# A change to a kernel

A Trainium2 kernel in raw Bass. Each change is traced through the code before it is run; then its result is given, and at the end why.

## The inputs

From the reference program:

~~~python
D_MODEL = 1024
BATCH = 1
SEQ = 512
DEPTH = 2
CHUNK = 64
HEAD_DIM = 64
A_Q_HEADS = 8
A_KV_HEADS = 2
A_WINDOW_CHUNKS = 1
B_CHANNELS = 512
B_CONV = 3
C_HEADS = 8
C_BACK_CHUNKS = 8
C_REL_MAX = 256
C_REL_SIZE = CHUNK + C_REL_MAX
D_FF = 2816
FFN_CONV = 3
ROPE_THETA = 10000.0
EPS = 1e-6
NEG_INF = -1e30
N_BRANCHES = 3
A_Q = A_Q_HEADS * HEAD_DIM
A_KV = A_KV_HEADS * HEAD_DIM
C_W = C_HEADS * HEAD_DIM
SPLIT_SIZES = (A_Q, A_KV, A_KV, B_CHANNELS, B_CHANNELS, B_CHANNELS, C_W, C_W, C_W, N_BRANCHES * D_MODEL)
IN_COLS = A_Q + 2 * A_KV + 3 * B_CHANNELS + 3 * C_W + N_BRANCHES * D_MODEL
kernel_name = "chunk_causal_hybrid_gated_trunk"
_drawn_inputs = setup_inputs
def setup_inputs(seed: int = 0) -> dict:
    key = jax.random.key(seed)
    ks = jax.random.split(key, 16)
    f32 = jnp.float32
    def nrm(k, shape, scale):
        return jax.random.normal(k, shape, f32) * scale
    return {
        "x": nrm(ks[0], (BATCH, SEQ, D_MODEL), 1.0),
        "mix_norm_g": 1.0 + nrm(ks[1], (DEPTH, D_MODEL), 0.05),
        "w_in": nrm(ks[2], (DEPTH, D_MODEL, IN_COLS), D_MODEL ** -0.5),
        "attn_sinks": nrm(ks[3], (DEPTH, A_Q_HEADS), 1.0),
        "conv_b_w": nrm(ks[4], (DEPTH, B_CONV, B_CHANNELS), B_CONV ** -0.5),
        "rel_bias": nrm(ks[5], (DEPTH, C_HEADS, C_REL_SIZE), 0.2),
        "w_o_a": nrm(ks[6], (DEPTH, A_Q, D_MODEL), A_Q ** -0.5),
        "w_o_b": nrm(ks[7], (DEPTH, B_CHANNELS, D_MODEL), B_CHANNELS ** -0.5),
        "w_o_c": nrm(ks[8], (DEPTH, C_W, D_MODEL), C_W ** -0.5),
        "w_out": nrm(ks[9], (DEPTH, D_MODEL, D_MODEL), D_MODEL ** -0.5),
        "ffn_norm_g": 1.0 + nrm(ks[10], (DEPTH, D_MODEL), 0.05),
        "w_up": nrm(ks[11], (DEPTH, D_MODEL, 2 * D_FF), D_MODEL ** -0.5),
        "ffn_conv_w": nrm(ks[12], (DEPTH, FFN_CONV, 2 * D_FF), FFN_CONV ** -0.5),
        "w_down": nrm(ks[13], (DEPTH, D_FF, D_MODEL), D_FF ** -0.5),
        "final_norm_g": 1.0 + nrm(ks[14], (D_MODEL,), 0.05),
    }
def setup_inputs(seed=0):
    import zlib
    import numpy as np
    out = dict(_drawn_inputs(seed))
    spreads = {}
    factors = {'attn_sinks': 8.0, 'rel_bias': 3.185}
    for name, (base, spread) in spreads.items():
        noise = np.random.default_rng([zlib.crc32(name.encode()), seed]).standard_normal(out[name].shape)
        drawn = base * np.exp(spread * noise) if base else spread * noise
        out[name] = __import__('jax').numpy.asarray(drawn.astype(out[name].dtype))
    for name, factor in factors.items():
        out[name] = (out[name] * factor).astype(out[name].dtype)
    return out
~~~

## The kernel

This version passes the check below. Parts that the changes do not touch are left out, as marked.

~~~python
from contextlib import ExitStack
import numpy as np
import concourse.bass as bass
from concourse import mybir
F32 = mybir.dt.float32
F32R = mybir.dt.float32r
ALU = mybir.AluOpType
ACT = mybir.ActivationFunctionType
P = 128
D_MODEL = 1024
SEQ = 512
DEPTH = 2
CHUNK = 64
# ... lines 14 to 25 left out
NO_MAX_YET = 3e38
KT = D_MODEL // P
TT = SEQ // P
HALF = P // 2
PAIRS = 4
FF_T = D_FF // P
SCALE = HEAD_DIM ** -0.5
TILES = 8
U_A = 0
U_C = U_A + 6
U_B = U_C + 12
U_MERGE = U_B + 12
U_OUT = U_MERGE + 36
# ... lines 39 to 46 stand in the diff
O_OUT = U_MERGE + 3 * 2 * KT
O_UP = O_OUT + KT
O_DOWN = O_UP + 2 * FF_T
OUTS = O_DOWN + KT
A_START = U_C + 1
C_START = U_MERGE + 14
# ... lines 53 to 55 left out
REL_EXT = 2 * SEQ
class Tally:
    def __init__(self, sem, per_layer, credit=0):
        self.sem, self.per_layer, self.credit = sem, per_layer, credit
    def after(self, l, n):
        return l * self.per_layer + (n + (1 + self.credit))
def merge_group(u):
    g, part = divmod(u - U_MERGE, 3)
    return g // 4, g % 4, part
def unit_outs(u):
    if u < U_MERGE:
        return [u]
    g, part = divmod(u - U_MERGE, 3)
    first = U_MERGE + 4 * g
    return [[first], [first + 1], [first + 2, first + 3]][part]
def head_at(slot):
    for off, start in ((0, A_START), (8, C_START)):
        h = slot - start
# ... lines 74 to 79 stand in the diff
    return list(range(max(t - 1, 0), t + 1)) if off == 0 else list(range(t + 1))
def build_trunk(nc, xT, weights, g_first, params, rope, rel, outT):
    ctx = ExitStack()
    with ctx:
        def sb(name, shape, dt=F32):
            return ctx.enter_context(nc.sbuf_tensor(name, shape, dt))
        def sem(name):
            return ctx.enter_context(nc.semaphore(name))
        rel_ext_dram = nc.dram_tensor("rel_ext_dram", [DEPTH * C_HEADS, REL_EXT], F32, kind="Internal").ap()
        x = sb("x", [P, KT, SEQ])
        xg_hi = sb("xg_hi", [P, KT, SEQ], F32R)
        xg_lo = sb("xg_lo", [P, KT, SEQ], F32R)
        rnorm = sb("rnorm", [P, SEQ])
        sq_sum = sb("sq_sum", [P, SEQ])
        raw = sb("raw", [P, RAW_SLOTS, TILES * P])
        w_hi = sb("w_hi", [P, HI_SLOTS, TILES * P], F32R)
        w_lo = sb("w_lo", [P, LO_SLOTS, TILES * P], F32R)
# ... lines 97 to 102 stand in the diff
        minus_half = sb("minus_half", [P, TT])
        ms = sb("ms", [P, TT])
        r_tok = sb("r_tok", [P, TT])
        mask_a = sb("mask_a", [P, 2 * P])
        neg_max = sb("neg_max", [P, 16 * TT])
        denom = sb("denom", [P, 16 * TT])
        sink_e = sb("sink_e", [P, 8 * TT])
        tmp = [sb(f"tmp{i}", [P, SEQ + 2]) for i in range(4)]
        sb("zone", [P, 44 * SEQ])
        zone_at = nc.sbuf_base - 4 * 44 * SEQ
        sb("soft", [P, 1280 + TT * SEQ])
        soft_at = nc.sbuf_base - 4 * (1280 + TT * SEQ)
        def view(name, base, start, shape, dt=F32):
            return nc.alloc_sbuf_tensor_at(name, [P] + shape, dt, offset=base + 4 * start)
        T = SEQ
        qa = view("qa", zone_at, 0, [PAIRS, T])
        ka = view("ka", zone_at, 4 * T, [T])
        va = view("va", zone_at, 5 * T, [TT, P])
        rope_sb = view("rope_sb", zone_at, 6 * T, [2, T])
        merged = view("merged", zone_at, 0, [KT, T])
        qc = view("qc", zone_at, 8 * T, [PAIRS, T])
        kc = view("kc", zone_at, 12 * T, [PAIRS, T])
# ... lines 125 to 140 left out
        psum = ctx.enter_context(nc.psum_tensor("psum", [P, 8, SEQ], F32))
        raw_in = [sem(f"raw_in{i}") for i in range(RAW_SLOTS)]
        x_in = [sem(f"x_in{i}") for i in range(4)]
# ... lines 144 to 147 left out
        unit_steps = Tally(sem("unit_steps"), 2 * UNITS, 2 * HI_SLOTS)
        scores_done = Tally(sem("scores_done"), 16 * TT)
        probt_done = Tally(sem("probt_done"), 16 * TT)
# ... lines 151 to 154 left out
        hi_ready = Tally(sem("hi_ready"), UNITS - 1, -1)
        xhi_ready = Tally(sem("xhi_ready"), 2 * KT)
        sq_ready = Tally(sem("sq_ready"), 2 * KT, -KT)
        rnorm_ready = Tally(sem("rnorm_ready"), 2)
        rot_done = Tally(sem("rot_done"), 5)
# ... lines 160 to 165 stand in the diff
        o_hi_ready = Tally(sem("o_hi_ready"), 8)
        gate_ready = Tally(sem("gate_ready"), 3 * KT)
        mix_hi_ready = Tally(sem("mix_hi_ready"), KT)
        ff_act = Tally(sem("ff_act"), 4 * FF_T)
        evac = Tally(sem("evac"), OUTS, 4)
# ... lines 171 to 173 left out
        par_ready = Tally(sem("par_ready"), 1)
        nsink_ready = Tally(sem("nsink_ready"), 1)
# ... lines 176 to 181 stand in the diff
        prob_ready = Tally(sem("prob_ready"), 16 * TT)
        o_lo_ready = Tally(sem("o_lo_ready"), 8)
        merged_sum = Tally(sem("merged_sum"), 2 * KT)
        mix_lo_ready = Tally(sem("mix_lo_ready"), KT)
        ff_vec = Tally(sem("ff_vec"), 7 * FF_T)
        out_ready = sem("out_ready")
        first_squares = sem("first_squares")
# ... lines 189 to 194 stand in the diff
            return unit_steps.after(l, 2 * u + 1)
        def wait(eng, tally, l, n):
            eng.wait_ge(tally.sem, tally.after(l, n))
        def hi_wait(eng, l, u):
            if isinstance(u, int) and u == 0:
                wait(eng, hi0_ready, l, 0)
            else:
                wait(eng, hi_ready, l, u)
        block = ctx.enter_context(nc.Block())
        @block.sync
        def _(sp):
            def load_units(l, quad):
                for slot in range(RAW_SLOTS):
                    u = quad * RAW_SLOTS + slot
                    sp.wait_ge(lo_ready.sem, lo_ready.after(l, u - RAW_SLOTS))
                    sp.dma_start(raw[:, slot, :],
                                 weights[bass.ds(l * UNITS + u, 1)].rearrange("a p n -> p (a n)")
                                 ).then_inc(raw_in[slot], 16)
            def load_rope(l):
                sp.wait_ge(unit_steps.sem, unit_steps.after(l, -1))
                sp.dma_start(rope_sb[:], rope).then_inc(rope_in, 16)
            def load_bias(l):
                sp.wait_ge(rel_stored, 16)
                rows = bass.AP(tensor=rel_ext_dram.tensor, offset=0,
                               ap=[[C_HEADS * REL_EXT, DEPTH], [1, P], [REL_EXT, C_HEADS], [1, SEQ]])
                sp.dma_start(bias[:], rows[bass.ds(l, 1)].rearrange("a p h n -> (a p) h n")).then_inc(bias_in, 16)
            for i in range(4):
                sp.dma_start(x[:, 2 * i:2 * i + 2, :], xT.rearrange("(k p) t -> p k t", p=P)[:, 2 * i:2 * i + 2, :]
                             ).then_inc(x_in[i], 16)
            with sp.Fori(0, DEPTH) as l:
                load_units(l, 0)
                load_rope(l)
                with sp.Fori(1, U_B // RAW_SLOTS + 1) as q:
                    load_units(l, q)
                load_bias(l)
                with sp.Fori(U_B // RAW_SLOTS + 1, UNITS // RAW_SLOTS) as q:
                    load_units(l, q)
            for k in range(KT):
                sp.wait_ge(out_ready, k + 1)
                sp.dma_start(outT.rearrange("(k p) t -> p k t", p=P)[:, k, :],
                             x_out[:, k, :]).then_inc(out_stored, 16)
            sp.wait_ge(out_stored, 16 * KT)
        @block.gpsimd
        def _(pool):
            pool.sem_inc(lo_ready.sem, lo_ready.credit)
            nc.gpsimd.memset(ident[:], 0.0).then_inc(zeros_set, 1)
# ... lines 241 to 251 stand in the diff
                nc.gpsimd.tensor_tensor(w_hi[:, 0, :], raw[:, 0, :],
                                        ones[:, 0:1].to_broadcast([P, TILES * P]), ALU.mult).then_inc(hi0_ready.sem, 1)
            def row_factors(l, norm):
                wait(pool, ms_ready, l, norm)
                nc.gpsimd.tensor_tensor(r_tok[:], ms[:], minus_half[:], ALU.pow).then_inc(rtok_ready.sem, 1)
# ... lines 257 to 281 stand in the diff
                                         ).then_inc(xhi_ready.sem, 1)
                def square():
                    nc.scalar.activation(sq_sum[:] if k == 0 else tmp[k % 2][:, 2:], x[:, k, :], ACT.Square
# ... lines 285 to 287 left out
            def row_factor_out(l, norm):
                wait(act, rb_done, l, norm)
                nc.scalar.copy(rnorm[:], psum[:, RB_BANK, :]).then_inc(rnorm_ready.sem, 1)
            def rotate(l, u):
                wait(act, evac, l, u)
                for q in range(4):
# ... lines 294 to 300 stand in the diff
                off, h_s, h_t, h_v = stages
                if h_v is not None and h_v % 2:
                    pair = (off + h_v) // 2
                    hi = ya_hi if off == 0 else ybc_hi
                    wait(act, pv_done, l, off + h_v)
                    nc.scalar.copy(hi[:, h_v // 2, :], psum[:, O_BANK, :]).then_inc(o_hi_ready.sem, 1)
                for t in range(TT):
                    if h_t is not None:
                        n, kts = item(off, h_t, t), key_tiles(off, t)
                        wait(act, probt_done, l, n)
                        nc.scalar.copy(prob_t[:, kts[0]:kts[-1] + 1, t * P:(t + 1) * P],
                                       psum[:, PT_BANK + n % 2, 0:len(kts) * P].rearrange("p (k q) -> p k q", q=P)
                                       ).then_inc(probt_ready.sem, 1)
                    if h_s is not None:
                        n, width = item(off, h_s, t), len(key_tiles(off, t)) * P
# ... lines 316 to 319 left out
                        if off == 0:
                            head = h_s // 2 + 4 * (h_s % 2)
                            nc.scalar.activation(sink_e[:, n:n + 1], neg_sink[:, head:head + 1], ACT.Exp, scale=-1.0,
                                                 bias=neg_max[:, n:n + 1]).then_inc(sink_done.sem, 1)
            act.dma_start(g0[:], g_first).then_inc(g_in, 16)
            act.dma_start(rel_tab[0:DEPTH * C_HEADS, :], rel).then_inc(rel_in, 16)
            act.dma_start(par_all[:], params.rearrange("l p n -> p l n")).then_inc(par_in, 16)
            act.wait_ge(g_in, 16)
            for k in range(KT):
                act.wait_ge(x_in[k // 2], 16)
# ... lines 330 to 332 left out
            act.dma_start(rel_ext_dram, rel_ext[0:DEPTH * C_HEADS, :]).then_inc(rel_stored, 16)
            with act.Fori(0, DEPTH) as l:
# ... lines 335 to 341 stand in the diff
                        rotate(l, u)
                    if u == U_C + 0 or U_C + 9 <= u < U_C + 13:
                        m = 0 if u == U_C else u - (U_C + 9) + 1
                        wait(act, vt_done, l, m)
                        if m == 0:
                            nc.scalar.copy(va[:], psum[:, PT_BANK, :].rearrange("p (t f) -> p t f", f=P)
                                           ).then_inc(v_ready.sem, 1)
                        else:
                            nc.scalar.copy(vc[:, :, (m - 1) * P:m * P],
                                           psum[:, SCORE_BANK + m % 2, :].rearrange("p (t f) -> p t f", f=P)
                                           ).then_inc(v_ready.sem, 1)
                    if U_B <= u < U_MERGE:
# ... lines 354 to 359 left out
                        if part == 2:
                            wait(act, convb, l, 5 * c + 3)
                            nc.scalar.copy(ybc_hi[:, c, :], wide[2 + c % 2][:]).then_inc(yb_hi_ready.sem, 1)
                    if U_MERGE <= u < U_OUT:
                        br, mp, part = merge_group(u)
                        if part < 2:
                            wait(act, evac, l, unit_outs(u)[0])
                            nc.scalar.activation(tmp[2 + part][:, 2:], tmp[part][:, 2:], ACT.Tanh, scale=0.5
                                                 ).then_inc(gate_ready.sem, 1)
                        elif br == 2:
                            for m in (2 * mp, 2 * mp + 1):
                                wait(act, merged_sum, l, KT + m)
                                nc.scalar.activation(mix_hi[:, m, :], merged[:, m, :], ACT.Identity, scale=0.5
# ... lines 373 to 384 stand in the diff
                        nc.scalar.activation(wide[2 * b + j][:], tmp[2 * b + j][:, 2:], ACT.Identity,
                                             scale=par[:, bass.ds(i * 6 + (PCF + 3 * (FF_T * j + b) + 2), 1)]
# ... lines 387 to 390 left out
                    nc.scalar.copy(ff_hi[:, bass.ds(i * 2 + b, 1), :].rearrange("p a t -> p (a t)"), wide[4 + b][:]
# ... lines 392 to 394 left out
                with act.Fori(1, FF_T // 2) as i:
                    up_pair(i, 0)
# ... lines 397 to 403 stand in the diff
                            split_x(l + 1, 0, k, par[:, PGN + k:PGN + k + 1])
            row_factor_out(DEPTH, 0)
        @block.tensor
        def _(pe):
# ... lines 408 to 414 stand in the diff
                        gap(i // 3)
                    if before:
                        before(i)
                    w = w_hi[:, slot, i * P:(i + 1) * P]
                    nc.tensor.matmul(dst, w, a_hi, start=first, stop=False)
                    m = nc.tensor.matmul(dst, w, a_lo, start=False, stop=False)
                m.then_inc(unit_steps.sem, 1)
                if gap:
# ... lines 423 to 429 stand in the diff
            def x_waits(l, norm):
                def before(k):
                    wait(pe, xhi_ready, l, norm * KT + k)
                    wait(pe, xlo_ready, l, norm * KT + k)
                return before
            def sum_squares(l, norm):
                wait(pe, sum_step, l, (norm + 1) * (KT - 1) - 1)
                for t in range(TT):
                    m = nc.tensor.matmul(psum[:, MS_BANK, t:t + 1], sq_sum[:, t * P:(t + 1) * P], ones[:],
                                         start=True, stop=True)
                m.then_inc(sumsq_done.sem, 1)
            def spread_row_factors(l, norm):
                wait(pe, rtok_ready, l, norm)
                for t in range(TT):
                    m = nc.tensor.matmul(psum[:, RB_BANK, t * P:(t + 1) * P],
                                         r_tok[:, t:t + 1].to_broadcast([P, P]), ident[:], start=True, stop=True)
# ... lines 446 to 463 stand in the diff
                wait(pe, prob_ready, l, n)
# ... lines 465 to 468 left out
                for b in range(len(kts)):
                    m = nc.tensor.transpose(psum[:, PT_BANK + n % 2, b * P:(b + 1) * P],
                                            prob[t][:, b * P:(b + 1) * P], ident[:])
                m.then_inc(probt_done.sem, 1)
            def weighted_values(l, off, h):
                at = HALF * (h % 2)
                wait(pe, probt_ready, l, item(off, h, TT - 1))
                if h % 2 == 0 and (off or h):
                    wait(pe, o_lo_ready, l, (off + h) // 2 - 1)
                if off == 0:
                    for t in range(TT):
                        kts = key_tiles(off, t)
# ... lines 481 to 490 left out
            def transpose_values(l, m, u):
                wait(pe, evac, l, u)
# ... lines 493 to 499 left out
            def extra(l, u, gap):
                if (u, gap) == (0, 3):
                    sum_squares(l, 0)
                if (u, gap) == (1, 1):
                    spread_row_factors(l, 0)
                if (u, gap) == (U_C + 1, 0):
                    transpose_values(l, 0, U_C - 1)
                if U_C + 10 <= u < U_C + 14 and gap == 0:
                    transpose_values(l, u - (U_C + 10) + 1, u - 2)
                stages = head_at(u)
                if stages:
                    off, h_s, h_t, h_v = stages
                    if gap == 0 and h_v is not None:
                        weighted_values(l, off, h_v)
                    if h_t is not None:
                        transpose_probs(l, off, h_t, gap)
                    if h_s is not None:
                        scores(l, off, h_s, gap)
            with pe.Fori(0, DEPTH) as l:
                for u in range(U_OUT):
                    outs = unit_outs(u)
                    for o in outs:
                        pe.wait_ge(evac.sem, evac.after(l, o - (PROJ_BANKS if o >= PROJ_BANKS else PROJ_BANKS + 1)))
                    before = x_waits(l, 0) if u == 0 else None
                    if len(outs) == 1:
                        tiles = x_tiles(outs[0] % PROJ_BANKS)
                    else:
                        br, mp, _ = merge_group(u)
                        y_hi, y_lo = (ya_hi, ya_lo) if br == 1 else (ybc_hi, ybc_lo)
                        tiles = [(psum[:, o % PROJ_BANKS, :], y_hi[:, k, :], y_lo[:, k, :], k == 0, k == 3)
                                 for o in outs for k in range(4)]
                        if mp == 0:
                            if br == 0:
                                wait(pe, yb_hi_ready, l, 3)
                                wait(pe, convb, l, 19)
# ... lines 535 to 541 stand in the diff
                        pe.wait_ge(evac.sem, evac.after(l, O_OUT + j - 3 + i * 4))
                        tiles = [(psum[:, j, :], mix_hi[:, k, :], mix_lo[:, k, :], k == 0, k == KT - 1)
                                 for k in range(KT)]
# ... lines 545 to 551 stand in the diff
                        def norm_steps(gap, j=j):
                            if (j, gap) == (0, 3):
                                sum_squares(l, 1)
# ... lines 555 to 561 stand in the diff
                    up_units(i)
                for u in range(U_DOWN, UNITS):
                    tiles = []
                    for i in range(TILES):
                        m, k = divmod((u - U_DOWN) * TILES + i, FF_T)
                        if k == 0 or i == 0:
                            wait(pe, evac, l, O_DOWN + m - 4)
                        tiles.append((psum[:, m % 4, :], ff_hi[:, k, :], ff_lo[:, k, :], k == 0, k == FF_T - 1))
                    def ff_waits(i, u=u):
                        pair = (u - U_DOWN) * TILES + i
# ... lines 572 to 578 stand in the diff
        def _(dve):
            dve.sem_inc(evac.sem, evac.credit)
            nc.vector.memset(ones[:], 1.0)
            nc.vector.memset(minus_half[:], -0.5)
            for i in range(4):
                nc.vector.memset(tmp[i][:, 0:2], 0.0)
            for half, masked in ((0, (1, 0, 0, 1)), (1, (1, 1, 0, 0))):
                for chunk in range(4):
                    last = nc.vector.memset(mask_a[HALF * half:HALF * half + HALF, chunk * CHUNK:(chunk + 1) * CHUNK],
                                            MASKED if masked[chunk] else 0.0)
            last.then_inc(consts_set, 1)
            def unit_wait(l, u):
                dve.wait_ge(unit_steps.sem, unit_done(l, u))
            def scaled(dst, bank, factor=1.0):
                return nc.vector.scalar_tensor_tensor(dst, psum[:, bank, :], factor, rnorm[:], ALU.mult, ALU.mult)
            def add_square(l, norm, k, parity):
                wait(dve, sq_ready, l, norm * KT + k)
                nc.vector.tensor_tensor(sq_sum[:], sq_sum[:], tmp[parity][:, 2:], ALU.add).then_inc(sum_step.sem, 1)
            def lo_of_x(l, norm, k, gain):
                wait(dve, xhi_ready, l, norm * KT + k)
                nc.vector.scalar_tensor_tensor(xg_lo[:, k, :], x[:, k, :], gain, xg_hi[:, k, :].bitcast(F32),
                                               ALU.mult, ALU.subtract).then_inc(xlo_ready.sem, 1)
            def mean_square(l, norm):
                wait(dve, sumsq_done, l, norm)
                nc.vector.tensor_scalar(ms[:], psum[:, MS_BANK, 0:TT], 1.0 / D_MODEL, EPS, ALU.mult, ALU.add
                                        ).then_inc(ms_ready.sem, 1)
            def rope_out(l, u):
                dst = qa[:, u, :] if u < 4 else ka[:]
                wait(dve, evac, l, u)
                nc.vector.tensor_tensor(dst, wide[u % 2][:], rope_sb[:, 0, :], ALU.mult).then_inc(rope_mul.sem, 1)
# ... lines 609 to 612 left out
                nc.vector.tensor_tensor(dst, dst, wide[2 + u % 2][:], ALU.add).then_inc(qk_ready.sem, 1)
            def yb_lo(l, c):
                wait(dve, yb_hi_ready, l, c)
                nc.vector.tensor_tensor(ybc_lo[:, c, :], wide[2 + c % 2][:], ybc_hi[:, c, :].bitcast(F32),
                                        ALU.subtract).then_inc(convb.sem, 1)
            def mix_lo_part(l, m):
                wait(dve, mix_hi_ready, l, m)
                nc.vector.scalar_tensor_tensor(mix_lo[:, m, :], merged[:, m, :], 0.5, mix_hi[:, m, :].bitcast(F32),
                                               ALU.mult, ALU.subtract).then_inc(mix_lo_ready.sem, 1)
            def normalise(l, off, h, t):
                n, width = item(off, h, t), len(key_tiles(off, t)) * P
                wait(dve, exp_done, l, n)
                if off == 0:
                    wait(dve, sink_done, l, n)
                    nc.vector.tensor_tensor(denom[:, n:n + 1], denom[:, n:n + 1], sink_e[:, n:n + 1], ALU.add
                                            ).then_inc(denom_done.sem, 1)
                    wait(dve, denom_done, l, n)
                nc.vector.reciprocal(denom[:, n:n + 1], denom[:, n:n + 1]).then_inc(recip_done.sem, 1)
# ... lines 631 to 637 stand in the diff
                off, h_s, h_t, h_v = stages
                if h_v is not None and h_v % 2:
                    hi, lo = (ya_hi, ya_lo) if off == 0 else (ybc_hi, ybc_lo)
                    wait(dve, o_hi_ready, l, (off + h_v) // 2)
                    nc.vector.tensor_tensor(lo[:, h_v // 2, :], psum[:, O_BANK, :],
                                            hi[:, h_v // 2, :].bitcast(F32), ALU.subtract).then_inc(o_lo_ready.sem, 1)
                if h_s is not None:
                    for t in range(TT):
                        n, kts = item(off, h_s, t), key_tiles(off, t)
                        width = len(kts) * P
                        if off == 0:
                            head = h_s // 2 + 4 * (h_s % 2)
                            add = mask_a[:, 2 * P - width:]
# ... lines 651 to 653 left out
                        else:
                            add, start = bias[:, h_s, width - 1::-1], NO_MAX_YET
                        wait(dve, scores_done, l, n)
                        dve.sem_inc(scores_seen, 1)
                        nc.vector.tensor_tensor_reduce(
                            out=prob[t][:, 0:width], in0=psum[:, SCORE_BANK + n % 2, 0:width], in1=add,
                            scale=-1.0, scalar=start, op0=ALU.add, op1=ALU.min,
                            accum_out=neg_max[:, n:n + 1]).then_inc(logits_ready.sem, 1)
                        if t:
                            normalise(l, off, h_s, t - 1)
                    normalise(l, off, h_s, TT - 1)
            rows, near = DEPTH * C_HEADS, CHUNK
            far = REL_EXT - near - C_REL_SIZE
            dve.wait_ge(rel_in, 16)
            nc.vector.tensor_copy(rel_ext[0:rows, 0:near], rel_tab[0:rows, 0:1].to_broadcast([rows, near])
# ... lines 669 to 676 left out
            for k in range(KT):
                if k > 2:
                    dve.wait_ge(sum_step.sem, k - 2)
                nc.vector.tensor_tensor(sq_sum[:] if k == 0 else tmp[k % 2][:, 2:], x[:, k, :], x[:, k, :], ALU.mult
                                        ).then_inc(first_squares, 1)
                if k:
# ... lines 683 to 685 left out
                    nc.vector.tensor_tensor(sq_sum[:], sq_sum[:], tmp[k % 2][:, 2:], ALU.add).then_inc(sum_step.sem, 1)
            dve.wait_ge(par_in, 16)
            with dve.Fori(0, DEPTH) as l:
# ... lines 689 to 694 left out
                for u in range(U_OUT):
                    outs = unit_outs(u)
# ... lines 697 to 702 left out
                    if u < 5:
                        scaled(wide[u % 2][:], banks[0], SCALE if u < 4 else 1.0).then_inc(evac.sem, 1)
                        if u:
                            rope_out(l, u - 1)
                    elif u == 5:
                        scaled(tmp[u % 2][:, 2:], banks[0]).then_inc(evac.sem, 1)
                        rope_out(l, 4)
                    elif u < U_C + 4:
                        scaled(qc[:, u - U_C, :], banks[0], SCALE).then_inc(evac.sem, 1)
                    elif u < U_C + 8:
                        scaled(kc[:, u - U_C - 4, :], banks[0]).then_inc(evac.sem, 1)
                    elif u < U_B:
                        scaled(tmp[u % 2][:, 2:], banks[0]).then_inc(evac.sem, 1)
                    elif u < U_MERGE:
                        c, part = divmod(u - U_B, 3)
                        y = wide[2 + c % 2]
                        scaled(wide[(0, 1, 4)[part]][:], banks[0]).then_inc(evac.sem, 1)
                        if part == 0 and c:
                            yb_lo(l, c - 1)
                        if part == 1:
                            wait(dve, evac, l, u)
                            nc.vector.tensor_tensor(tmp[c % 2][:, 2:], wide[0][:], wide[1][:], ALU.mult
                                                    ).then_inc(convb.sem, 1)
                        if part == 2:
                            wait(dve, tapb_done, l, c)
                            for tap in (1, 0):
                                nc.vector.scalar_tensor_tensor(
                                    y[:], tmp[c % 2][:, tap:tap + SEQ], par[:, PCB + 3 * c + tap:PCB + 3 * c + tap + 1],
                                    y[:], ALU.mult, ALU.add).then_inc(convb.sem, 1)
                                wait(dve, convb, l, 5 * c + 2 - tap)
                            wait(dve, evac, l, u)
                            nc.vector.tensor_tensor(y[:], y[:], wide[4][:], ALU.mult).then_inc(convb.sem, 1)
                    else:
                        br, mp, part = merge_group(u)
                        if part < 2:
                            if br == 2 or (br, mp > 0) == (1, True):
                                wait(dve, merged_sum, l, (br - 1) * KT + 2 * mp - 2 + part)
                            scaled(tmp[part][:, 2:], banks[0]).then_inc(evac.sem, 1)
                            if u == U_MERGE:
                                yb_lo(l, 3)
                            if br == 2 and part == 0 and mp:
                                mix_lo_part(l, 2 * mp - 2)
                                mix_lo_part(l, 2 * mp - 1)
                        else:
                            for b, m in enumerate((2 * mp, 2 * mp + 1)):
                                wait(dve, gate_ready, l, br * KT + m)
                                dst = merged[:, m, :] if br == 0 else tmp[b][:, 2:]
                                nc.vector.scalar_tensor_tensor(dst, tmp[2 + b][:, 2:], 1.0, psum[:, banks[b], :],
                                                               ALU.add, ALU.mult).then_inc(evac.sem, 1)
                            for b, m in enumerate((2 * mp, 2 * mp + 1) if br else ()):
                                wait(dve, evac, l, outs[b])
                                nc.vector.tensor_tensor(merged[:, m, :], merged[:, m, :], tmp[b][:, 2:], ALU.add
                                                        ).then_inc(merged_sum.sem, 1)
                            if br == 2 and mp == 3:
                                mix_lo_part(l, 6)
                                mix_lo_part(l, 7)
                    if u == U_MERGE:
                        dve.wait_ge(bias_in, l * 16 + 16)
                        nc.vector.memset(bias[0:HALF, :, 0:CHUNK], MASKED).then_inc(bias_masked, 1)
                        dve.wait_ge(bias_masked, l + 1)
                    softmax_stage(l, u + 1)
                def residual(bank, k):
                    nc.vector.tensor_tensor(x[:, k, :], x[:, k, :], psum[:, bank, :], ALU.add).then_inc(evac.sem, 1)
                for k in range(KT):
                    unit_wait(l, U_OUT + k)
                    residual(k % 4, k)
# ... lines 769 to 774 left out
                def up_pair(i, b, first=False):
                    g_in_, v_in_, yg, yv, th = tmp[2 * b], tmp[2 * b + 1], wide[2 * b], wide[2 * b + 1], wide[4 + b]
                    for j in range(2):
                        unit_wait(l, i * 4 + (U_UP + 2 * b + j))
                        if first and j == 0:
                            wait(dve, rnorm_ready, l, 1)
                        scaled(tmp[2 * b + j][:, 2:], 2 * b + j).then_inc(evac.sem, 1)
                    for tap in (1, 0):
                        for j, (src, y) in enumerate(((g_in_, yg), (v_in_, yv))):
                            if tap == 1:
                                wait(dve, ff_act, l, 4 * b + j + i * 8)
                                wait(dve, evac, l, O_UP + 2 * b + j + i * 4)
                            else:
                                wait(dve, ff_vec, l, 7 * b + j + i * 14)
                            nc.vector.scalar_tensor_tensor(
                                y[:], src[:, tap:tap + SEQ], par[:, bass.ds(i * 6 + (PCF + 3 * (FF_T * j + b) + tap), 1)],
                                y[:], ALU.mult, ALU.add).then_inc(ff_vec.sem, 1)
                    wait(dve, ff_act, l, 4 * b + 2 + i * 8)
                    wait(dve, ff_vec, l, 7 * b + 3 + i * 14)
                    nc.vector.scalar_tensor_tensor(th[:], th[:], 1.0, yg[:], ALU.add, ALU.mult).then_inc(ff_vec.sem, 1)
# ... lines 795 to 798 left out
                    at = bass.ds(i * 2 + b, 1)
                    nc.vector.tensor_tensor(ff_lo[:, at, :].rearrange("p a t -> p (a t)"), th[:],
                                            ff_hi[:, at, :].rearrange("p a t -> p (a t)").bitcast(F32),
                                            ALU.subtract).then_inc(ff_vec.sem, 1)
# ... lines 803 to 807 left out
                for k in range(KT):
                    unit_wait(l, U_DOWN + (k * FF_T + FF_T - 1) // TILES)
                    residual(k % 4, k)
                    def add():
# ... lines 812 to 825 left out
def _units(w_in, w_o_a, w_o_b, w_o_c, w_out, w_up, w_down):
# ... lines 827 to 829 left out
    for l in range(DEPTH):
# ... lines 831 to 835 left out
        at = np.cumsum([0, 512, 128, 128, 512, 512, 512, 512, 512, 512])
# ... lines 837 to 839 left out
        tiles = []
# ... lines 841 to 893 left out
~~~

## The check

Each version is built for the chip and then run in the instruction-level simulator with its race detector on. The run must end, and the outputs must be finite and agree with the reference within bounds. A version can fail by a data race, a semaphore race, a deadlock, NaN or inf, wrong values, a read of memory that it has not written, or a refusal by the build. The simulator fills memory that was never written with NaN and refuses most reads of bytes that still belong to an earlier tile.

## Change 1, to the kernel above

~~~diff
--- before.py
+++ after.py
@@ -39,8 +39,8 @@
 U_UP = U_OUT + KT
 U_DOWN = U_UP + 2 * FF_T
 UNITS = U_DOWN + FF_T * KT // TILES
-assert UNITS % 4 == 0 and U_UP % 2 == 0 and (U_UP + 4) % 4 == (U_UP % 4)
-RAW_SLOTS, HI_SLOTS, LO_SLOTS = 4, 4, 2
+assert UNITS % 4 == 0 and U_OUT % 2 == 0 and U_UP % 2 == 0
+RAW_SLOTS, HI_SLOTS, LO_SLOTS = 4, 2, 2
 PROJ_BANKS = 3
 SCORE_BANK, PT_BANK, O_BANK = 3, 5, 7
 MS_BANK, RB_BANK = 5, 6
@@ -74,6 +74,11 @@
         if 0 <= h < 8 + 2:
             return off, (h if h < 8 else None), (h - 1 if 0 <= h - 1 < 8 else None), (h - 2 if 0 <= h - 2 < 8 else None)
     return None
+def split_head(slot):
+    for off, start in ((0, A_START), (8, C_START)):
+        if 0 <= slot + 1 - start < 8:
+            return off, slot + 1 - start
+    return None
 def item(off, h, t):
     return (off + h) * TT + t
 def key_tiles(off, t):
@@ -97,6 +102,9 @@
         par_all = sb("par_all", [P, DEPTH, NPAR])
         par = sb("par", [P, NPAR])
         g0 = sb("g0", [P, KT])
+        q_split = sb("q_split", [P, 2, SEQ], F32R)
+        k_twice = sb("k_twice", [P, 2, SEQ], F32R)
+        k_lo = sb("k_lo", [P, SEQ], F32R)
         neg_sink = sb("neg_sink", [P, A_Q_HEADS])
         ident = sb("ident", [P, P])
         ones = sb("ones", [P, 1])
@@ -160,6 +168,7 @@
         v_ready = Tally(sem("v_ready"), 5)
         tapb_done = Tally(sem("tapb_done"), 4)
         yb_hi_ready = Tally(sem("yb_hi_ready"), 4)
+        qk_hi_ready = Tally(sem("qk_hi_ready"), 16)
         exp_done = Tally(sem("exp_done"), 16 * TT)
         sink_done = Tally(sem("sink_done"), 8 * TT)
         probt_ready = Tally(sem("probt_ready"), 16 * TT)
@@ -176,6 +185,7 @@
         rope_mul = Tally(sem("rope_mul"), 10)
         qk_ready = Tally(sem("qk_ready"), 5)
         convb = Tally(sem("convb"), 20)
+        qk_lo_ready = Tally(sem("qk_lo_ready"), 16)
         logits_ready = Tally(sem("logits_ready"), 16 * TT)
         denom_done = Tally(sem("denom_done"), 8 * TT)
         recip_done = Tally(sem("recip_done"), 16 * TT)
@@ -189,6 +199,10 @@
         hi0_ready = Tally(sem("hi0_ready"), 1)
         lo_ready = Tally(sem("lo_ready"), UNITS, RAW_SLOTS)
         rtok_ready = Tally(sem("rtok_ready"), 2)
+        def head_rows(off, h):
+            own, other = HALF * (h % 2), HALF * (1 - h % 2)
+            own, other = slice(own, own + HALF), slice(other, other + HALF)
+            return own, other, (qa if off == 0 else qc)[own, h // 2, :], ka[own, :] if off == 0 else kc[own, h // 2, :]
         def hi_used(l, u):
             return unit_steps.after(l, 2 * u)
         def unit_done(l, u):
@@ -241,11 +255,12 @@
             pool.wait_ge(zeros_set, 1)
             nc.gpsimd.affine_select(out=ident[:], in_=ident[:], compare_op=ALU.not_equal, fill=1.0, base=0,
                                     pattern=[[-1, P]], channel_multiplier=1).then_inc(ident_set, 1)
-            def lo_part(l, u, raw_slot, lo_slot):
+            def lo_part(l, u, raw_slot):
                 hi_wait(pool, l, u)
                 pool.wait_ge(unit_steps.sem, unit_done(l, u - LO_SLOTS))
-                nc.gpsimd.tensor_tensor(w_lo[:, lo_slot, :], raw[:, raw_slot, :],
-                                        w_hi[:, raw_slot, :].bitcast(F32), ALU.subtract).then_inc(lo_ready.sem, 1)
+                slot = raw_slot % 2
+                nc.gpsimd.tensor_tensor(w_lo[:, slot, :], raw[:, raw_slot, :],
+                                        w_hi[:, slot, :].bitcast(F32), ALU.subtract).then_inc(lo_ready.sem, 1)
             def first_hi_part(l):
                 pool.wait_ge(unit_steps.sem, hi_used(l, -HI_SLOTS))
                 pool.wait_ge(raw_in[0], l * (16 * (UNITS // RAW_SLOTS)) + 16)
@@ -257,25 +272,25 @@
             pool.wait_ge(consts_set, 1)
             with pool.Fori(0, DEPTH) as l:
                 first_hi_part(l)
-                lo_part(l, 0, 0, 0)
-                lo_part(l, 1, 1, 1)
+                lo_part(l, 0, 0)
+                lo_part(l, 1, 1)
                 row_factors(l, 0)
                 with pool.Fori(0, (U_UP - 2) // 4) as q:
                     for j in range(2, 6):
-                        lo_part(l, q * 4 + j, j % 4, j % 2)
-                lo_part(l, U_UP, U_UP % 4, 0)
-                lo_part(l, U_UP + 1, (U_UP + 1) % 4, 1)
+                        lo_part(l, q * 4 + j, j % 4)
+                lo_part(l, U_UP, U_UP % 4)
+                lo_part(l, U_UP + 1, (U_UP + 1) % 4)
                 row_factors(l, 1)
                 with pool.Fori((U_UP + 2) // 4, UNITS // 4) as q:
                     for j in range(4):
-                        lo_part(l, q * 4 + j, j, j % 2)
+                        lo_part(l, q * 4 + j, j)
             row_factors(DEPTH, 0)
         @block.scalar
         def _(act):
-            def hi_part(l, u, slot):
+            def hi_part(l, u, raw_slot):
                 act.wait_ge(unit_steps.sem, hi_used(l, u - HI_SLOTS))
-                act.wait_ge(raw_in[slot], l * (16 * (UNITS // 4)) + (u - slot) * 4 + 16)
-                nc.scalar.copy(w_hi[:, slot, :], raw[:, slot, :]).then_inc(hi_ready.sem, 1)
+                act.wait_ge(raw_in[raw_slot], l * (16 * (UNITS // 4)) + (u - raw_slot) * 4 + 16)
+                nc.scalar.copy(w_hi[:, raw_slot % 2, :], raw[:, raw_slot, :]).then_inc(hi_ready.sem, 1)
             def split_x(l, norm, k, gain):
                 def hi():
                     nc.scalar.activation(xg_hi[:, k, :], x[:, k, :], ACT.Identity, scale=gain
@@ -294,7 +309,24 @@
                     r = nc.scalar.copy(wide[2 + u % 2][32 * q:32 * q + 32, :],
                                        wide[u % 2][32 * (q ^ 1):32 * (q ^ 1) + 32, :])
                 r.then_inc(rot_done.sem, 1)
+            def split_qk_hi(l, slot):
+                if not split_head(slot):
+                    return
+                off, h = split_head(slot)
+                own, other, q, k = head_rows(off, h)
+                if h == 0:
+                    if off == 0:
+                        wait(act, qk_ready, l, 4)
+                    else:
+                        wait(act, evac, l, U_C + 7)
+                if off or h > 1:
+                    wait(act, scores_done, l, item(off, h, TT - 1) - 2 * TT)
+                if off or h < 2:
+                    nc.scalar.copy(k_twice[own, h % 2, :], k)
+                    nc.scalar.copy(k_twice[other, h % 2, :], k)
+                nc.scalar.copy(q_split[own, h % 2, :], q).then_inc(qk_hi_ready.sem, 1)
             def softmax_stage(l, slot):
+                split_qk_hi(l, slot)
                 stages = head_at(slot)
                 if not stages:
                     return
@@ -335,7 +367,7 @@
                 for u in range(1, HI_SLOTS):
                     hi_part(l, u, u)
                 for u in range(U_OUT):
-                    hi_part(l, u + HI_SLOTS, u % 4)
+                    hi_part(l, u + HI_SLOTS, (u + HI_SLOTS) % 4)
                     if u == 0:
                         row_factor_out(l, 0)
                     if u < 5:
@@ -373,12 +405,12 @@
                                                      ).then_inc(mix_hi_ready.sem, 1)
                     softmax_stage(l, u + 1)
                 for k in range(KT):
-                    hi_part(l, U_OUT + HI_SLOTS + k, (U_OUT + k) % 4)
+                    hi_part(l, U_OUT + HI_SLOTS + k, (U_OUT + HI_SLOTS + k) % 4)
                     wait(act, evac, l, O_OUT + k)
                     split_x(l, 1, k, par[:, PG2 + k:PG2 + k + 1])
                 def up_pair(i, b, first=False):
                     for j in range(2):
-                        hi_part(l, U_UP + HI_SLOTS + 2 * b + j + i * 4, (U_UP + 2 * b + j) % 4)
+                        hi_part(l, U_UP + HI_SLOTS + 2 * b + j + i * 4, (U_UP + HI_SLOTS + 2 * b + j) % 4)
                         if first and j == 0:
                             row_factor_out(l, 1)
                         wait(act, evac, l, O_UP + 2 * b + j + i * 4)
@@ -397,7 +429,7 @@
                     up_pair(i, 1)
                 for u in range(U_DOWN, UNITS):
                     if u + HI_SLOTS < UNITS:
-                        hi_part(l, u + HI_SLOTS, u % 4)
+                        hi_part(l, u + HI_SLOTS, (u + HI_SLOTS) % 4)
                     for k in range(KT):
                         if (k * FF_T + FF_T - 1) // TILES == u - U_DOWN:
                             wait(act, evac, l, O_DOWN + k)
@@ -408,7 +440,7 @@
             pe.sem_inc(unit_steps.sem, unit_steps.credit)
             pe.wait_ge(consts_set, 1)
             pe.wait_ge(ident_set, 1)
-            def weight_unit(l, u, slot, lo_slot, tiles, before=None, gap=None):
+            def weight_unit(l, u, slot, tiles, before=None, gap=None):
                 hi_wait(pe, l, u)
                 for i, (dst, a_hi, a_lo, first, _) in enumerate(tiles):
                     if gap and i in (0, 3, 6):
@@ -423,7 +455,7 @@
                     gap(3)
                 wait(pe, lo_ready, l, u)
                 for i, (dst, a_hi, _, _, last) in enumerate(tiles):
-                    m = nc.tensor.matmul(dst, w_lo[:, lo_slot, i * P:(i + 1) * P], a_hi, start=False, stop=last)
+                    m = nc.tensor.matmul(dst, w_lo[:, slot, i * P:(i + 1) * P], a_hi, start=False, stop=last)
                 m.then_inc(unit_steps.sem, 1)
             def x_tiles(bank):
                 return [(psum[:, bank, :], xg_hi[:, k, :], xg_lo[:, k, :], k == 0, k == KT - 1) for k in range(KT)]
@@ -446,18 +478,17 @@
                 m.then_inc(rb_done.sem, 1)
             def scores(l, off, h, t):
                 n, kts = item(off, h, t), key_tiles(off, t)
-                j, at = h // 2, HALF * (h % 2)
-                q = (qa if off == 0 else qc)[at:at + HALF, j, t * P:(t + 1) * P]
-                keys = slice(kts[0] * P, (kts[-1] + 1) * P)
-                k = ka[at:at + HALF, keys] if off == 0 else kc[at:at + HALF, j, keys]
-                if h == 0 and t == 0:
-                    if off == 0:
-                        wait(pe, qk_ready, l, 4)
-                    else:
+                keys, queries = slice(kts[0] * P, (kts[-1] + 1) * P), slice(t * P, (t + 1) * P)
+                own = head_rows(off, h)[0]
+                if t == 0:
+                    wait(pe, qk_lo_ready, l, off + h)
+                    if off and h == 0:
                         wait(pe, v_ready, l, 4)
                 if t >= 2 or h > 0:
                     wait(pe, logits_ready, l, n - 2)
-                m = nc.tensor.matmul(psum[:, SCORE_BANK + n % 2, 0:len(kts) * P], q, k, start=True, stop=True)
+                dst = psum[:, SCORE_BANK + n % 2, 0:len(kts) * P]
+                nc.tensor.matmul(dst, q_split[:, h % 2, queries], k_twice[:, h % 2, keys], start=True, stop=False)
+                m = nc.tensor.matmul(dst, q_split[own, h % 2, queries], k_lo[own, keys], start=False, stop=True)
                 m.then_inc(scores_done.sem, 1)
             def transpose_probs(l, off, h, t):
                 n, kts = item(off, h, t), key_tiles(off, t)
@@ -535,7 +566,7 @@
                             else:
                                 wait(pe, o_hi_ready, l, 3 if br == 1 else 7)
                                 wait(pe, o_lo_ready, l, 3 if br == 1 else 7)
-                    weight_unit(l, u, u % 4, u % 2, tiles, before, lambda gap, u=u: extra(l, u, gap))
+                    weight_unit(l, u, u % 2, tiles, before, lambda gap, u=u: extra(l, u, gap))
                 with pe.Fori(0, KT // 4) as i:
                     for j in range(4):
                         u = U_OUT + j
@@ -545,7 +576,7 @@
                         def mix_waits(k):
                             wait(pe, mix_hi_ready, l, k)
                             wait(pe, mix_lo_ready, l, k)
-                        weight_unit(l, i * 4 + u, u % 4, u % 2, tiles, mix_waits if j == 0 else None)
+                        weight_unit(l, i * 4 + u, u % 2, tiles, mix_waits if j == 0 else None)
                 def up_units(i, first=False):
                     for j in range(4):
                         u = U_UP + j
@@ -555,7 +586,7 @@
                             if (j, gap) == (1, 1):
                                 spread_row_factors(l, 1)
                         pe.wait_ge(evac.sem, evac.after(l, O_UP + j - 4 + i * 4))
-                        weight_unit(l, i * 4 + u, u % 4, u % 2, x_tiles(j),
+                        weight_unit(l, i * 4 + u, u % 2, x_tiles(j),
                                     x_waits(l, 1) if first and j == 0 else None, norm_steps if first else None)
                 up_units(0, first=True)
                 with pe.Fori(1, FF_T // 2) as i:
@@ -572,7 +603,7 @@
                         if pair < FF_T:
                             wait(pe, ff_act, l, 4 * pair + 3)
                             wait(pe, ff_vec, l, 7 * pair + 6)
-                    weight_unit(l, u, u % 4, u % 2, tiles, ff_waits)
+                    weight_unit(l, u, u % 2, tiles, ff_waits)
             sum_squares(DEPTH, 0)
             spread_row_factors(DEPTH, 0)
         @block.vector
@@ -631,7 +662,18 @@
                 wait(dve, recip_done, l, n)
                 nc.vector.tensor_scalar(prob[t][:, 0:width], prob[t][:, 0:width], denom[:, n:n + 1], None, ALU.mult
                                         ).then_inc(prob_ready.sem, 1)
+            def split_qk_lo(l, slot):
+                if not split_head(slot):
+                    return
+                off, h = split_head(slot)
+                own, other, q, k = head_rows(off, h)
+                wait(dve, qk_hi_ready, l, off + h)
+                if off or h < 2:
+                    nc.vector.tensor_tensor(k_lo[own, :], k, k_twice[own, h % 2, :].bitcast(F32), ALU.subtract)
+                nc.vector.tensor_tensor(q_split[other, h % 2, :], q, q_split[own, h % 2, :].bitcast(F32), ALU.subtract
+                                        ).then_inc(qk_lo_ready.sem, 1)
             def softmax_stage(l, slot):
+                split_qk_lo(l, slot)
                 stages = head_at(slot)
                 if not stages:
                     return
~~~

### Trace

1. Hunks in order.
- Constants: `HI_SLOTS` goes from 4 to 2, the assert changes, and RAW and LO stay 4 and 2. This touches the `unit_steps` credit `2 * HI_SLOTS`, now 4.
- `split_head(slot)` is new: head `slot + 1 - start`, one slot ahead of the score stage.
- New SBUF buffers: `q_split` and `k_twice` [128, 2, 512] F32R, and `k_lo` [128, 512] F32R. `w_hi` shrinks to two slots.
- New tallies `qk_hi_ready` and `qk_lo_ready`, 16 per layer; `head_rows`.
- Pool: `lo_part` drops `lo_slot` and uses `raw_slot % 2` for both `w_lo` and `w_hi`.
- Act: `hi_part` writes `w_hi[:, raw_slot % 2, :]`; the callers pass `(u + HI_SLOTS) % 4`; `split_qk_hi` is added.
- PE: one `slot` serves hi and lo; `scores` becomes two matmuls in one bank; the direct `qk_ready` wait is removed.
- DVE: `split_qk_lo` is added before each softmax stage.

2. Constants. U_C = 6, U_B = 18, U_MERGE = 30, U_OUT = 66, U_UP = 74. With D_FF = 2816, FF_T = 22, so U_DOWN = 118 and UNITS = 118 + 176/8 = 140. 140 % 4 = 0, and 66 and 74 are even, so the assert holds. Slot numbers: unit u uses raw slot u % 4 and hi and lo slot u % 2. In the dynamic loops the step is 4, so parity stays fixed. In `hi_part`, `(u - raw_slot) * 4 + 16` for u = 6, slot 2 gives 32, the second load of that slot, which is right.

3. Space. `w_hi` loses 2 × 4096 = 8192 bytes per partition; the new buffers take 4096 + 4096 + 2048 = 10240. Net growth is 2048 bytes. The total is not formed here.

4. New score arithmetic. For even h, own is rows 0-63. `q_split` own holds q hi, other holds q lo, and `k_twice` holds k hi in both halves. The first matmul therefore gives q_hi·k_hi + q_lo·k_hi, and the second adds q_hi·k_lo. The first has start=True, the second start=False with the same columns, so it accumulates. For A heads h ≥ 2, the keys left by h % 2 are the same rows of `ka`, so skipping the copies is consistent.

5. Are all the score operands written before PE reads them? For h = 0 of A, Act and DVE run the split at u = 5 (slot 6). Act waits `qk_ready` for all five outputs; DVE's `rope_out(l, 4)` comes before its `softmax_stage` in the same trip. DVE waits `qk_hi_ready`, then increments `qk_lo_ready`; PE waits for it at unit 7, t = 0. The unsignalled copies precede the signalled one on the same queue, and the Trainium skill (PSUM page) describes ScalarE and VectorE queues as strict FIFO. Counts: heads 0 to 15 give l * 16 + off + h + 1. That matches.

6. Is reuse of `q_split`, `k_twice` and `k_lo` safe? At h = 2 Act waits `item(0, 2, 3) - 8 = 3`, the last score of head 0. At C head 0 the wait is item 35 - 8 = 27, A head 6 at t = 3, which is the last even head. DVE's overwrites follow Act's through `qk_hi_ready`. In layer 1 the `qk_ready` wait follows DVE's earlier `scores_done` waits. These reuses are closed.

7. Could the new waits form a cycle? Act at u = 7 waits for head 0's last score, in PE unit 7. That score needs `logits_ready` from DVE's slot-7 stage, whose exponentials Act issued at u = 6. Act also needs `hi_part(9)`, which waits only for the first step of unit 7. No cycle appears in the printed lines.

8. Now the smaller `w_hi` ring. A slot has two readers: PE's first pass over unit u, and Pool's `lo_part(u)`, which reads `w_hi[:, slot, :].bitcast(F32)`. Within a layer, the next writer of that slot is Act's `hi_part(u + 2)`. Its waits are `hi_used(l, u)` and `raw_in` for unit u + 2. Which of them covers Pool's read?
`hi_used(0, 0)` is 0 + 0 + 1 + 4 = 5. The credit gives 4, and the fifth increment is `m.then_inc(unit_steps.sem, 1)` after PE's hi loop of unit 0. PE's `wait(pe, lo_ready, l, u)` stands after that increment. So the value 5 says nothing about `lo_part(0)`.

9. Does `raw_in` close it? The load of unit v waits `lo_ready.after(l, v - RAW_SLOTS)`. In the old ring, `hi_part(u + 4)` waited for the load of u + 4, which waited for `lo_ready` of u, so Pool's read was ordered through the DMA. Now `hi_part(u + 2)` waits for the load of u + 2, which waited only for `lo_ready` of u - 2. For unit 2 at l = 0 the threshold is -2 + 1 + 4 = 3, already met by the credit of 4. The path is lost.

10. First trip by hand. Pool writes `w_hi[:, 0, :]`, increments `hi0_ready`, then issues `lo_part(0)`, reading slot 0. PE sees `hi0_ready`, runs its 16 matmuls of unit 0 with `w_hi` slot 0, and raises `unit_steps` to 5. Act at u = 0 runs `hi_part(0, 2, 2)`: `unit_steps` ≥ 5, `raw_in[2]` ≥ 16, then copies into `w_hi[:, 0, :]`. Between Pool's read and Act's write no printed semaphore stands. Lines before that loop are partly left out, but `hi_part` itself carries no `lo_ready` wait.

11. Does a middle trip have some indirect order? Act at u = 8 writes unit 10 into slot 0 after PE's first step of unit 8. Earlier Act waits on `evac` or scores reach completion of unit 7 at best, hence `lo_ready` of 7. Pool's `lo_part(8)` waits `hi_ready` 8 and unit 6 done, and then reads slot 0. The score gaps before PE's first step of unit 8 depend on DVE and Act, not on `lo_part(8)`. It remains unordered. In the last trip, `hi_part(139)` waits for the first step of 137, and its raw load follows `lo_ready` of 135; `lo_part(137)` is again uncovered.

12. Would the damage be seen otherwise? If Pool were late, `w_lo` would be raw of u minus hi of u + 2, giving wrong values. In ordinary timing Pool may finish during the matmuls, so values may still be right. The missing order exists on every schedule.

13. Weighing. The new score split closes on its waits. The space total stays unformed, a smaller doubt. The first fault met is at unit 2 of layer 0: Act's write of `w_hi` slot 0 against Pool's read in `lo_part(0)`, with nothing between them. The forecast is a data race reported by the detector.

Verdict before the run: it fails with a data race (chance of passing: 5 in 100).

### Result

The version failed with a data race.

~~~text
RaceCondition: Single-core race (core 0)
WRITE(w_hi) without proper synchronization with prior op READ(w_hi) which is Pool instruction #10, but this WRITE is only synchronized with Pool instructions through #9.
Prior Instruction I-290 :  PL TensorTensor wait:S[unit_steps]>=R[Pool_tmp_287] out=[dt.float32r@w_lo_set:[[2048, 128], [1, 1024]]] in=[dt.float32@raw_set:[[4096, 128], [1, 1024]], dt.float32@w_hi_set:[[2048, 128], [1, 1024]]] op=AluOpType.subtract  update:S[lo_ready]++1
Current Instruction I-498 : ACT TensorCopy wait:S[raw_in2]>=R[Activation_tmp_490] out=[dt.float32r@w_hi_set:[[2048, 128], [1, 1024]]] in=[dt.float32@raw_set+2048:[[4096, 128], [1, 1024]]]  update:S[hi_ready]++1
~~~

## Trying a fix

Steps 8 to 10 found it: READ(w_hi), Pool instruction #10 (I-290), is `lo_part`; I-498 is `hi_part` writing from raw slot 2. `hi_part` must wait for `lo_ready` of `u - HI_SLOTS`. `first_hi_part` lacks the same order after unit 138's `lo_part`.

~~~diff
--- before.py
+++ after.py
@@ -264,4 +264,5 @@
             def first_hi_part(l):
                 pool.wait_ge(unit_steps.sem, hi_used(l, -HI_SLOTS))
+                pool.wait_ge(lo_ready.sem, lo_ready.after(l, -HI_SLOTS))
                 pool.wait_ge(raw_in[0], l * (16 * (UNITS // RAW_SLOTS)) + 16)
                 nc.gpsimd.tensor_tensor(w_hi[:, 0, :], raw[:, 0, :],
@@ -290,4 +291,5 @@
             def hi_part(l, u, raw_slot):
                 act.wait_ge(unit_steps.sem, hi_used(l, u - HI_SLOTS))
+                act.wait_ge(lo_ready.sem, lo_ready.after(l, u - HI_SLOTS))
                 act.wait_ge(raw_in[raw_slot], l * (16 * (UNITS // 4)) + (u - raw_slot) * 4 + 16)
                 nc.scalar.copy(w_hi[:, raw_slot % 2, :], raw[:, raw_slot, :]).then_inc(hi_ready.sem, 1)
~~~

For unit 2 the new threshold is 0 + 1 + 4 = 5, one above the credit, so Act waits for `lo_part(0)`. At layer 1, -2 names unit 138. `lo_part(u)` needs only hi u, completion of u - 2 and earlier Pool work; units 74 and 75 precede `row_factors(l, 1)`, so no cycle appears. The remaining risks are the unformed SBUF total and a fault in the score split that this race hid. Chance of passing: 85 in 100.

The patched version passed the check.

The pass confirms that the named race is gone and that the new waits do not deadlock; the patched version was not run on a chip. The wait in `hi_part` cures the fault and keeps the two-slot ring. It gives up the overlap of Act's copy for unit u + 2 with Pool's subtract for unit u. The wait in `first_hi_part` was not tested alone, so its need is not proven. There the reader, `lo_part` of unit 138, and the writer are both Pool instructions over the same 128 partitions. Each Q7 core finishes its share of the read before it starts the write, so what was missing there is a semaphore order, not the order within each core. `load_units` could instead wait for `u - HI_SLOTS`, untested.

## Why change 1 failed

The rule is from the Trainium skill (the architecture page): engines run in parallel, and unsynced access to one memory is a real hazard. PE's first pass and Pool's subtract are separate reads of a slot, so the next writer must be ordered after both.

Before the change, the four-slot ring matched the raw ring, and the wait for the raw load brought the order after Pool's read with it. A chip could corrupt `w_lo` if Pool is late; not run.

The trace in hindsight. The forecast before the first run was right, and steps 8 to 10 decided it. Step 7 is false: "waits only for the first step of unit 7"; `hi_part(9)` also waits `raw_in[1]`, whose load needs `lo_ready` of 5. Step 11 is false: "reach completion of unit 7 at best"; at u = 7 ACT waits `probt_done` of item 3, raised in gap 3 of unit 8, after that unit's first step though still before its `lo_ready` wait, so the finding holds. The first run already settled step 3's space doubt, because a version is built before the detector runs, so the fix's forecast should not have kept the SBUF total as a risk. The pass of the patched version shows no second fault in the score split.

To carry over. When a ring of buffers is made shorter, list every reader of a slot and check that the next writer's waits reach each one: an order that came through another ring's loads can vanish.
